# A change to a kernel

A Trainium2 kernel in Tile for eight cores. Each change is traced through the code before it is run; then its result is given, and at the end why.

## The inputs

From the reference program:

~~~python
D_MODEL = 2048
BATCH = 1
SEQ = 256
DEPTH = 1
CHUNK = 64
HEAD_DIM = 64
A_Q_HEADS = D_MODEL // 2 // HEAD_DIM
A_KV_HEADS = A_Q_HEADS // 8
A_GROUP = A_Q_HEADS // A_KV_HEADS
A_WINDOW = 128
A_WINDOW_CHUNKS = A_WINDOW // CHUNK
B_HEADS = D_MODEL // 2 // HEAD_DIM
B_LEFT_CHUNKS = 8
B_REL_CLIP = 256
T5_BUCKETS = 32
T5_MAX_DIST = 128
D_FF = -(-8 * D_MODEL // (3 * 256)) * 256
A_QW = A_Q_HEADS * HEAD_DIM
A_KVW = A_KV_HEADS * HEAD_DIM
B_W = B_HEADS * HEAD_DIM
IN_COLS = A_QW + 2 * A_KVW + 3 * B_W + 2 * D_MODEL
EPS = 1e-6
NEG = -1e30
kernel_name = 'hybrid_swa_sink_chunk_relbias_block'
_drawn_inputs = setup_float32
def setup_float32(seed: int = 0) -> dict:
    key = jax.random.key(0)
    ks = jax.random.split(key, 17)
    def nrm(k, shape, scale):
        return jax.random.normal(k, shape, jnp.float32) * scale
    return {
        'x': nrm(ks[0], (BATCH, SEQ, D_MODEL), 1.0),
        'norm_mix_g': 1.0 + nrm(ks[1], (DEPTH, D_MODEL), 0.02),
        'w_in': nrm(ks[2], (DEPTH, D_MODEL, IN_COLS), D_MODEL ** -0.5),
        'q_norm_a': 1.0 + nrm(ks[3], (DEPTH, HEAD_DIM), 0.02),
        'k_norm_a': 1.0 + nrm(ks[4], (DEPTH, HEAD_DIM), 0.02),
        'sink_a': nrm(ks[5], (DEPTH, A_Q_HEADS), 1.0),
        't5_bias': nrm(ks[6], (T5_BUCKETS, A_Q_HEADS), 0.3),
        'q_norm_b': 1.0 + nrm(ks[7], (DEPTH, HEAD_DIM), 0.02),
        'k_norm_b': 1.0 + nrm(ks[8], (DEPTH, HEAD_DIM), 0.02),
        'rel_bias_b': nrm(ks[9], (DEPTH, B_HEADS, 2 * B_REL_CLIP + 1), 0.3),
        'w_branch_a': nrm(ks[10], (DEPTH, A_QW, D_MODEL), A_QW ** -0.5),
        'w_branch_b': nrm(ks[11], (DEPTH, B_W, D_MODEL), B_W ** -0.5),
        'w_out': nrm(ks[12], (DEPTH, D_MODEL, D_MODEL), D_MODEL ** -0.5),
        'norm_ffn_g': 1.0 + nrm(ks[13], (DEPTH, D_MODEL), 0.02),
        'w_ffn_gate': nrm(ks[14], (DEPTH, D_MODEL, D_FF), D_MODEL ** -0.5),
        'w_ffn_up': nrm(ks[15], (DEPTH, D_MODEL, D_FF), D_MODEL ** -0.5),
        'w_ffn_down': nrm(ks[16], (DEPTH, D_FF, D_MODEL), D_FF ** -0.5),
    }
def setup_float32(seed=0):
    import zlib
    import numpy as np
    out = dict(_drawn_inputs(seed))
    spreads = {}
    factors = {'norm_mix_g': 8.0,
     'q_norm_a': 8.0,
     'k_norm_a': 8.0,
     'sink_a': 8.0,
     'q_norm_b': 8.0,
     'k_norm_b': 8.0,
     'norm_ffn_g': 3.788}
    for name, (base, spread) in spreads.items():
        noise = np.random.default_rng([zlib.crc32(name.encode()), seed]).standard_normal(out[name].shape)
        drawn = base * np.exp(spread * noise) if base else spread * noise
        out[name] = __import__('jax').numpy.asarray(drawn.astype(out[name].dtype))
    for name, factor in factors.items():
        out[name] = (out[name] * factor).astype(out[name].dtype)
    return out
def setup_inputs():
    return {k: jnp.asarray(v).astype(jnp.bfloat16) for k, v in setup_float32(0).items()}
~~~

## The kernel

This version passes the check below.

~~~python
import ml_dtypes
import numpy as np
import concourse.bass as bass
from concourse import mybir
AX = ("core_a", "core_b", "hbm")
BF = mybir.dt.bfloat16
F16 = mybir.dt.float16
F32 = mybir.dt.float32
I32 = mybir.dt.int32
ALU = mybir.AluOpType
ACT = mybir.ActivationFunctionType
XY = mybir.AxisListType
ET = mybir.EngineType
EPS = 1e-6
NEG = -1e30
def input_shard_spec():
    return {
        "w_branch_a": (None, None, AX),
        "w_branch_b": (None, None, AX),
        "w_out": (None, None, AX),
        "w_ffn_gate": (None, None, AX),
        "w_ffn_up": (None, None, AX),
        "w_ffn_down": (None, None, AX),
        "norm_ffn_g": (None, AX),
    }
def _bucket_onehot():
    rel = np.arange(-256, 128)
    nb, max_exact = 16, 8
    ret = (rel > 0).astype(np.int32) * nb
    n = np.abs(rel)
    large = max_exact + (
        np.log(np.maximum(n, 1) / max_exact) / np.log(128 / max_exact) * (nb - max_exact)
    ).astype(np.int32)
    large = np.minimum(large, nb - 1)
    b = ret + np.where(n < max_exact, n, large)
    return (b[None, :] == np.arange(32)[:, None]).astype(ml_dtypes.bfloat16)
def _masks():
    m = np.zeros((2, 128, 256), np.float32)
    m[0, :64, 192:] = NEG
    m[1, :64, 192:] = NEG
    m[1, :64, :64] = NEG
    m[1, 64:, :128] = NEG
    return m[:, ::-1].astype(ml_dtypes.bfloat16)
def kernel(tc, ins, outs):
    nc = tc.nc
    PE, DVE, AC, PL, SP = nc.tensor, nc.vector, nc.scalar, nc.gpsimd, nc.sync
    G = [list(range(8))]
    out = outs[0]
    eye = np.eye(128, dtype=np.float32)
    c_ident = nc.inline_tensor(
        np.concatenate([eye, eye[::-1]], 1).astype(ml_dtypes.bfloat16), name="c_ident"
    )
    c_onehot = nc.inline_tensor(_bucket_onehot(), name="c_onehot")
    c_masks = nc.inline_tensor(_masks(), name="c_masks")
    fl = np.zeros((8, 2), np.float32)
    fl[:4, 0] = 1.0
    fl[4:, 1] = 1.0
    c_flags = nc.inline_tensor(fl, name="c_flags")
    e_dram = nc.dram_tensor("e_dram", [4, 384], BF)
    def ids(e):
        pid = e.partition_id()
        a = pid // 4
        g = pid % 4
        return pid, a, g
    def within(v, lo, hi):
        return nc.s_assert_within(
            v, lo, hi,
            skip_runtime_bounds_check_because="one of the two terms is always zero: pid // 4 is 0 or 1",
        )
    sp_pid, sp_a, sp_g = ids(SP)
    offq = 1280 + sp_g * 256 - sp_a * 1280
    offk = (1 - sp_a) * (1280 + sp_g * 256) + 1024
    offv = (1 - sp_a) * (2304 + sp_g * 256) + 1024
    dv_pid, dv_a, dv_g = ids(DVE)
    win = ins["w_in"][0].rearrange("(k p) n -> p k n", p=128)
    x = ins["x"][0].rearrange("(t p) d -> p t d", p=128)
    sb = tc.sbuf_pool(name="sb", bufs=1)
    tmp = tc.sbuf_pool(name="tmp", bufs=2)
    ps = tc.psum_pool(name="ps", bufs=1)
    with sb as sb, tmp as tmp, ps as ps, tc.manual_schedule(engines={ET.PE, ET.SP, ET.DVE, ET.Activation}):
        def bank(tag="acc", dt=F32, shape=None, bufs=None):
            return ps.tile(
                shape or [128, 512], dt, tag=tag, name=tag,
                bufs=bufs or {"acc": 4, "tp": 2, "pd": 2}[tag],
            )
        oT_all = sb.tile([128, 8, 2, 256], BF, name="oT_all")
        mT_all = sb.tile([128, 8, 2, 256], BF, name="mT_all")
        hT_all = sb.tile([128, 8, 2, 256], BF, name="hT_all")
        ss_all = sb.tile([128, 8, 2], F32, name="ss_all")
        act_all = sb.tile([128, 5, 8, 256], BF, name="act_all")
        acth_all = sb.tile([128, 9, 256], BF, name="acth_all")
        out_all = sb.tile([128, 2, 8, 256], BF, name="out_all")
        shared = [oT_all, mT_all, hT_all, ss_all, act_all, acth_all, out_all]
        zt = sb.tile([128, 256], BF, name="zt")
        DVE.memset(zt[:], 0.0)
        wz = bank()
        for i in range(18):
            PE.matmul(wz[:, 0:256], zt[:, 0:128], zt[:], start=True, stop=True)
        onesb = sb.tile([128, 1], BF, name="onesb")
        DVE.memset(onesb[:], 1.0)
        onesf = sb.tile([128, 128], F32, name="onesf")
        DVE.memset(onesf[:], 1.0)
        warm = sb.tile([128, 1], F32, name="warm")
        DVE.memset(warm[:], 0.0)
        ident2 = sb.tile([128, 256], BF, name="ident2")
        AC.dma_start(out=ident2[:], in_=c_ident[:, :])
        ident = ident2[:, 0:128]
        flip = ident2[:, 128:256]
        par = sb.tile([16, 128], BF, name="par")
        AC.dma_start(out=par[:], in_=ins["norm_mix_g"][0].rearrange("(k p) -> k p", p=128))
        oneh = sb.tile([32, 384], BF, name="oneh")
        AC.dma_start(out=oneh[:], in_=c_onehot[:, :])
        AC.activation(warm[:], warm[:], ACT.Exp)
        xs = sb.tile([128, 2, 2048], BF, name="xs", tag="xs")
        for j in range(4):
            SP.dma_start(
                out=xs[:, :, j * 512 : (j + 1) * 512], in_=x[:, :, j * 512 : (j + 1) * 512]
            )
        wqkv = sb.tile([128, 3, 16, 256], BF, name="wqkv", tag="wqkv")
        def load_sec(s, off, k, n=4):
            return SP.dma_start(
                out=wqkv[:, s, k : k + n, :], in_=win[:, k : k + n, bass.ds(off, 256)]
            )
        load_sec(0, offk, 0)
        load_sec(0, offk, 4)
        flags = sb.tile([128, 2], F32, name="flags")
        SP.dma_start(
            out=flags[:], in_=c_flags[bass.ds(sp_pid, 1), :].partition_broadcast(128)
        )
        t5s = sb.tile([32, 4], BF, name="t5s")
        SP.dma_start(out=t5s[:], in_=ins["t5_bias"][:, bass.ds(sp_g * 4, 4)])
        load_sec(0, offk, 8)
        rbs = sb.tile([4, 384], BF, name="rbs")
        SP.dma_start(out=rbs[:], in_=ins["rel_bias_b"][0, bass.ds(sp_g * 4, 4), 0:384])
        load_sec(0, offk, 12)
        load_sec(1, offq, 0)
        load_sec(1, offq, 4)
        par2 = sb.tile([6, 128], BF, name="par2")
        for i, n in enumerate(("q_norm_a", "k_norm_a", "q_norm_b", "k_norm_b")):
            src = ins[n][0:1, :]
            dup = bass.AP(src.tensor, src.offset, [[64, 1], [0, 2], [1, 64]])
            PL.dma_start(
                out=par2[2 + i : 3 + i, :].rearrange("o (r d) -> o r d", r=2), in_=dup
            )
        PL.dma_start(out=par2[0:2, :], in_=ins["norm_ffn_g"][0].rearrange("(k p) -> k p", p=128))
        hds, kos, vos = [], [], []
        for j in range(4):
            hds.append(DVE.snap(within((1 - dv_a) * j + dv_a * (dv_g // 2), 0, 3)))
            kos.append(DVE.snap(within((1 - dv_a) * (64 * j) + dv_a * (dv_g // 2) * 64, 0, 192)))
            vos.append(
                DVE.snap(within((1 - dv_a) * (64 * j) + dv_a * (128 + (dv_g // 2) * 64), 0, 192))
            )
        touch = sb.tile([128, 8], BF, name="touch")
        DVE.tensor_copy(touch[:], zt[:, bass.ds(kos[0], 8)])
        tp = bank("tp", BF, [128, 1024])
        PE.transpose(tp[:, 0:16], par[:, :], ident[0:16, 0:16])
        prm = sb.tile([128, 16], F32, name="prm")
        DVE.tensor_copy(prm[:], tp[:, 0:16])
        xT = sb.tile([128, 16, 256], F16, name="xT")
        ssx = sb.tile([128, 2, 4], F32, name="ssx")
        prmb = prm[:].rearrange("p (k o) -> p k o", o=1)
        for q in range(8):
            tp = bank(("tp", "pd", "acc", "tp")[q % 4], BF, [128, 1024])
            for i in range(2):
                k = 2 * q + i
                for t in range(2):
                    PE.transpose(
                        tp[:, i * 256 + t * 128 : i * 256 + t * 128 + 128],
                        xs[:, t, k * 128 : (k + 1) * 128], ident,
                    )
            if q % 2 == 0:
                DVE.tensor_tensor(
                    xT[:, 2 * q : 2 * q + 2, :],
                    tp[:, 0:512].rearrange("p (k r) -> p k r", k=2),
                    prmb[:, 2 * q : 2 * q + 2, :].to_broadcast([128, 2, 256]), ALU.mult,
                )
            else:
                for i in range(2):
                    k = 2 * q + i
                    AC.activation(
                        xT[:, k, :], tp[:, i * 256 : (i + 1) * 256], ACT.Copy, scale=prm[:, k : k + 1]
                    )
        def squares():
            for j in range(4):
                for t in range(2):
                    junk = tmp.tile([128, 512], BF, name="junk", tag="junk%d" % t)
                    xj = xs[:, t, j * 512 : (j + 1) * 512]
                    if t == 0:
                        AC.activation(junk[:], xj, ACT.Square, accum_out=ssx[:, t, j : j + 1])
                    else:
                        DVE.scalar_tensor_tensor(
                            junk[:], xj, 1.0, xj, ALU.mult, ALU.mult, accum_out=ssx[:, t, j : j + 1]
                        )
        def rsqrt(dst, z, n):
            y = dst
            DVE.tensor_scalar(
                y.bitcast(I32), z.bitcast(I32), -0.5, float(0x5F3759DF), ALU.mult, ALU.add
            )
            for _ in range(2):
                a = tmp.tile([128, n], F32, name="nwt", tag="nwt%d" % n)
                DVE.tensor_mul(a[:], y, y)
                DVE.scalar_tensor_tensor(a[:], a[:], -0.5, z, ALU.mult, ALU.mult)
                DVE.scalar_tensor_tensor(y, a[:], 1.5, y, ALU.add, ALU.mult)
        def sect(s):
            p = bank()
            def part(k0, k1):
                for k in range(k0, k1):
                    for t in range(2):
                        PE.matmul(
                            p[:, t * 256 : (t + 1) * 256], xT[:, k, t * 128 : (t + 1) * 128],
                            wqkv[:, s, k, :], start=(k == 0 and t == 0), stop=(k == 15),
                            skip_group_check=True,
                        )
            return p, part
        def rnorm(p, nm):
            sq = tmp.tile([128, 512], BF, name="sq")
            AC.activation(sq[:], p[:], ACT.Square)
            ssq = sb.tile([128, 2, 4], F32, name="ssq" + nm)
            DVE.reduce_sum(ssq[:], sq[:].rearrange("p (t h d) -> p t h d", t=2, h=4), XY.X)
            z = sb.tile([128, 2, 4], F32, name="z" + nm)
            DVE.scalar_tensor_tensor(
                z[:], ssq[:], 1.0 / 64,
                epsx[:].rearrange("p (t o) -> p t o", o=1).to_broadcast([128, 2, 4]),
                ALU.mult, ALU.add,
            )
            r = sb.tile([128, 2, 4], F32, name="r" + nm)
            rsqrt(r[:].rearrange("p t h -> p (t h)"), z[:].rearrange("p t h -> p (t h)"), 8)
            return r
        def transposed(src, nm, gain):
            tp = bank("tp", F16, [128, 1024])
            for c in range(2):
                for t in range(2):
                    PE.transpose(
                        tp[:, c * 256 + t * 128 : c * 256 + (t + 1) * 128],
                        src[:, t, c * 128 : (c + 1) * 128], identh[:],
                    )
            o = sb.tile([128, 2, 256], F16, name=nm)
            v = tp[:, 0:512].rearrange("p (c r) -> p c r", c=2)
            if gain is None:
                DVE.tensor_copy(o[:], v)
            else:
                DVE.tensor_scalar(o[:], v, gain, None, ALU.mult)
            return o
        pk, kpart = sect(0)
        kpart(0, 8)
        t5f = sb.tile([32, 4], BF, name="t5f")
        DVE.tensor_scalar(t5f[:], t5s[:], flags[0:32, 1:2], None, ALU.mult)
        selb = sb.tile([4, 4], BF, name="selb")
        DVE.tensor_scalar(selb[:], ident[0:4, 0:4], flags[0:4, 0:1], None, ALU.mult)
        ep = bank()
        PE.matmul(ep[0:4, 0:384], t5f[:], oneh[:], start=True, stop=False)
        PE.matmul(ep[0:4, 0:384], selb[:], rbs[:], start=False, stop=True)
        es = sb.tile([4, 384], BF, name="es")
        DVE.tensor_copy(es[:], ep[0:4, 0:384])
        squares()
        SP.dma_start(out=e_dram[:, :], in_=es[:])
        load_sec(1, offq, 8)
        load_sec(1, offq, 12)
        maskt = sb.tile([128, 256], BF, name="maskt")
        SP.dma_start(
            out=maskt[:],
            in_=c_masks[bass.ds(sp_a, 1), :, :].rearrange("o p c -> (o p) c"),
        )
        sinkb = sb.tile([128, 4], BF, name="sinkb")
        SP.dma_start(
            out=sinkb[:], in_=ins["sink_a"][0:1, bass.ds(sp_g * 4, 4)].partition_broadcast(128)
        )
        load_sec(2, offv, 0)
        ub = sb.tile([128, 4, 257], BF, name="ub")
        SP.dma_start(
            out=ub[:, :, 0:256], in_=bass.AP(e_dram, 1, [[1, 128], [384, 4], [1, 256]])
        )
        for k in range(4, 16, 4):
            load_sec(2, offv, k)
        wg = sb.tile([128, 2, 16, 256], BF, name="wg", tag="wg")
        for s in range(2):
            off = 4352 + 2048 * s + sp_pid * 256
            for k in range(0, 16, 8):
                SP.dma_start(out=wg[:, s, k : k + 8, :], in_=win[:, k : k + 8, bass.ds(off, 256)])
        xres = sb.tile([128, 2, 256], BF, name="xres")
        SP.dma_start(out=xres[:], in_=x[:, :, bass.ds(sp_pid * 256, 256)])
        wbr = sb.tile([128, 16, 256], BF, name="wbr")
        for i, n in enumerate(("w_branch_b", "w_branch_a")):
            SP.dma_start(
                out=wbr[:, i * 8 : i * 8 + 8, :],
                in_=ins[n][0].rearrange("(k p) n -> p k n", p=128),
            )
        tp = bank("tp", BF, [128, 1024])
        PE.transpose(tp[:, 0:6], par2[:, :], ident[0:6, 0:6])
        prm2 = sb.tile([128, 6], F32, name="prm2")
        DVE.tensor_copy(prm2[:], tp[:, 0:6])
        kpart(8, 16)
        identh = sb.tile([128, 128], F16, name="identh")
        DVE.tensor_copy(identh[:], ident)
        msx = sb.tile([128, 2], F32, name="msx")
        DVE.reduce_sum(msx[:], ssx[:], XY.X)
        zx = sb.tile([128, 2], F32, name="zx")
        DVE.tensor_scalar(zx[:], msx[:], 1.0 / 2048, EPS, ALU.mult, ALU.add)
        epsx = sb.tile([128, 2], F32, name="epsx")
        DVE.tensor_scalar(epsx[:], zx[:], EPS, None, ALU.mult)
        gq = sb.tile([128, 4], F32, name="gq")
        DVE.scalar_tensor_tensor(gq[:, 0:1], prm2[:, 2:3], 0.125, prm2[:, 3:4], ALU.mult, ALU.mult)
        DVE.scalar_tensor_tensor(gq[:, 1:2], prm2[:, 4:5], 0.125, prm2[:, 5:6], ALU.mult, ALU.mult)
        DVE.tensor_mul(gq[:, 2:3], gq[:, 0:1], flags[:, 1:2])
        DVE.scalar_tensor_tensor(
            gq[:, 3:4], gq[:, 1:2], flags[:, 0:1], gq[:, 2:3], ALU.mult, ALU.add
        )
        gf = sb.tile([128, 2], F32, name="gf")
        DVE.tensor_scalar(gf[:], prm2[:, 0:2], 0.5, None, ALU.mult)
        twoI = sb.tile([128, 128], BF, name="twoI")
        DVE.tensor_scalar(twoI[:], ident, 2.0, None, ALU.mult)
        pq, qpart = sect(1)
        rk = rnorm(pk, "k")
        ksel = sb.tile([128, 2, 4, 64], F16, name="ksel")
        pkv = pk[:].rearrange("p (t n) -> p t n", t=2)
        for j in range(4):
            DVE.tensor_tensor(
                ksel[:, :, j, :], pkv[:, :, bass.ds(kos[j], 64)],
                rk[:, :, bass.ds(hds[j], 1)].to_broadcast([128, 2, 64]), ALU.mult,
            )
        qpart(0, 16)
        rx = sb.tile([128, 2], F32, name="rx")
        rsqrt(rx[:], zx[:], 2)
        dg = sb.tile([128, 2, 128], F32, name="dg")
        for t in range(2):
            DVE.tensor_scalar(dg[:, t, :], ident, rx[:, t : t + 1], None, ALU.mult)
        for j in range(4):
            PL.tensor_tensor(ub[:, j, 0:256], ub[:, j, 0:256], maskt[:], ALU.add)
        negb = sb.tile([128, 1], F32, name="negb")
        DVE.tensor_scalar(negb[:], flags[:, 0:1], NEG, None, ALU.mult)
        DVE.tensor_scalar(
            ub[:, :, 256:257].rearrange("p j o -> p (j o)"), sinkb[:], flags[:, 1:2], negb[:, 0:1],
            ALU.mult, ALU.add,
        )
        pv, vpart = sect(2)
        vpart(0, 2)
        kT = transposed(ksel[:].rearrange("p t h d -> p t (h d)"), "kT", None)
        rq = rnorm(pq, "q")
        qn = sb.tile([128, 8, 64], F16, name="qn")
        DVE.tensor_tensor(
            qn[:], pq[:].rearrange("p (a d) -> p a d", d=64),
            rq[:].rearrange("p t (h o) -> p (t h) o", o=1).to_broadcast([128, 8, 64]), ALU.mult,
        )
        vpart(2, 11)
        psS = []
        for j in range(4):
            p = bank("acc" if j < 2 else "pd")
            PE.matmul(p[:, 0:129], flip, ub[:, j, 128:257], start=True, stop=False, skip_group_check=True)
            PE.matmul(p[:, 129:386], flip, ub[:, j, :], start=False, stop=False, skip_group_check=True)
            psS.append(p)
            if j == 1:
                vpart(11, 13)
        qT = transposed(qn[:].rearrange("p (t h) d -> p t (h d)", t=2), "qT", gq[:, 3:4])
        vpart(13, 16)
        for j in range(4):
            p = psS[j]
            b0, c = (j % 2) * 64, j // 2
            q_, k_ = qT[b0 : b0 + 64, c, :], kT[b0 : b0 + 64, c, :]
            PE.matmul(p[:, 0:128], q_[:, 0:128], k_[:, 0:128], start=False, stop=True, skip_group_check=True)
            PE.matmul(p[:, 129:385], q_[:, 128:256], k_, start=False, stop=True, skip_group_check=True)
        P, ls = [], []
        vn = sb.tile([128, 2, 256], BF, name="vn")
        for t in range(2):
            AC.activation(
                vn[:, t, :], pv[:, t * 256 : (t + 1) * 256], ACT.Copy, scale=rx[:, t : t + 1]
            )
        def soft1(j):
            p = psS[j]
            nm = tmp.tile([128, 2], F32, name="nm", bufs=4)
            DVE.reduce_max(nm[:, 1:2], p[:, 129:386], XY.X)
            DVE.reduce_max(nm[:, 0:1], p[:, 0:129], XY.X)
            DVE.tensor_scalar(nm[:], nm[:], -1.0, None, ALU.mult)
            pt = sb.tile([128, 386], BF, name="P%d" % j)
            l = tmp.tile([128, 2], F32, name="l", bufs=4)
            AC.activation(pt[:, 0:129], p[:, 0:129], ACT.Exp, bias=nm[:, 0:1], accum_out=l[:, 0:1])
            AC.activation(pt[:, 129:386], p[:, 129:386], ACT.Exp, bias=nm[:, 1:2], accum_out=l[:, 1:2])
            P.append(pt)
            ls.append(l)
        def soft2(j):
            pt, l = P[j], ls[j]
            ri = tmp.tile([128, 2], F32, name="ri", bufs=4)
            DVE.reciprocal(ri[:], l[:])
            DVE.tensor_scalar(pt[:, 0:128], pt[:, 0:128], ri[:, 0:1], None, ALU.mult)
            DVE.tensor_scalar(pt[:, 129:385], pt[:, 129:385], ri[:, 1:2], None, ALU.mult)
        vsel = sb.tile([128, 2, 4, 64], BF, name="vsel")
        th = sb.tile([128, 2, 2, 256], F32, name="th", tag="th")
        Rx = sb.tile([128, 256], F32, name="Rx")
        def gate(s, m):
            p = bank()
            def part(k0, k1):
                for k in range(k0, k1):
                    PE.matmul(
                        p[:, 0:256], wg[:, s, k, m * 128 : (m + 1) * 128], xT[:, k, :],
                        start=(k == 0), stop=(k == 15),
                    )
            def fin():
                DVE.tensor_tensor(th[:, s, m, :], p[:, 0:256], Rx[:], ALU.mult)
                AC.activation(th[:, s, m, :], th[:, s, m, :], ACT.Tanh, scale=0.5)
            return part, fin
        PT = []
        def ptrans(j):
            tp = bank("tp", BF, [128, 1024])
            for i, o in enumerate((0, 129, 257)):
                PE.transpose(tp[:, i * 128 : (i + 1) * 128], P[j][:, o : o + 128], ident)
            o = sb.tile([128, 384], BF, name="PT%d" % j)
            DVE.tensor_copy(o[:], tp[:, 0:384])
            PT.append(o)
        oT = sb.tile([128, 2, 256], BF, name="oT")
        def attnv(c):
            po = bank()
            for jj in range(2):
                j = 2 * c + jj
                o_ = po[jj * 64 : jj * 64 + 64, :]
                PE.matmul(o_[:, 0:128], vsel[:, 0, j, :], PT[j][:, 0:128], start=True, stop=True)
                PE.matmul(o_[:, 128:256], vsel[:, 0, j, :], PT[j][:, 128:256], start=True, stop=False)
                PE.matmul(o_[:, 128:256], vsel[:, 1, j, :], PT[j][:, 256:384], start=False, stop=True)
            return DVE.tensor_copy(oT[:, c, :], po[:, 0:256])
        cc_cm = tc.collective(
            replica_groups=G, shared_outs=[t[:] for t in shared], sems=20
        )
        with cc_cm as cc:
            nsem = [0]
            def bcast(dst, src, pat):
                s = cc.sems[nsem[0]]
                nsem[0] += 1
                n = cc.remote_dma_broadcast_einops(dst, src, remote_sem=s, repeat=pat)
                cc.wait_inc(s, n, acquire=[dst])
            g00, f00 = gate(0, 0)
            soft1(0)
            soft1(1)
            g00(0, 8)
            pr = bank()
            for t in range(2):
                PE.matmul(pr[:, t * 128 : (t + 1) * 128], onesf[:], dg[:, t, :], start=True, stop=True)
            DVE.tensor_copy(Rx[:], pr[:, 0:256])
            g00(8, 16)
            soft2(0)
            soft1(2)
            for j in range(4):
                DVE.tensor_copy(vsel[:, :, j, :], vn[:, :, bass.ds(vos[j], 64)])
            ptrans(0)
            soft2(1)
            soft1(3)
            g10, f10 = gate(1, 0)
            g10(0, 6)
            ptrans(1)
            soft2(2)
            g10(6, 10)
            attnv(0)
            bcast(oT_all[:, :, 0, :], oT[:, 0, :], "R p r -> S p R r")
            f00()
            g10(10, 16)
            ptrans(2)
            soft2(3)
            g01, f01 = gate(0, 1)
            g01(0, 6)
            ptrans(3)
            g01(6, 9)
            o_done = attnv(1)
            bcast(oT_all[:, :, 1, :], oT[:, 1, :], "R p r -> S p R r")
            f10()
            g01(9, 16)
            f01()
            g11, f11 = gate(1, 1)
            g11(0, 16)
            f11()
            def after(dma, inst):
                tc.add_manual_dep(
                    dma.ins, inst.ins.name,
                    mybir.DependencyInfo(mybir.DependencyClass.Sync, mybir.DependencyReason.DATA),
                    reason="exchange goes into the DMA queues before the later weights",
                )
            wo = sb.tile([128, 16, 256], BF, name="wo", tag="xs")
            wor = ins["w_out"][0].rearrange("(k p) n -> p k n", p=128)
            gr = ins["w_ffn_gate"][0].rearrange("(k p) n -> p k n", p=128)
            ur = ins["w_ffn_up"][0].rearrange("(k p) n -> p k n", p=128)
            for k in range(0, 16, 8):
                SP.dma_start(out=wo[:, k : k + 8, :], in_=wor[:, k : k + 8, :])
            wgt0 = sb.tile([128, 16, 256], BF, name="wgt0")
            wmid = sb.tile([128, 16, 768], BF, name="wmid")
            wup1 = sb.tile([128, 16, 384], BF, name="wup1", tag="wg")
            def load_wgt0(k):
                return SP.dma_start(out=wgt0[:, k : k + 4, :], in_=gr[:, k : k + 4, 0:256])
            after(load_wgt0(0), o_done)
            mT = sb.tile([128, 2, 256], BF, name="mT")
            for m in range(2):
                pb, pa = bank(), bank()
                def br(p, lo, c, first, last):
                    for i in range(4):
                        PE.matmul(
                            p[:, 0:256], wbr[:, (lo + i) * 2 + c, m * 128 : (m + 1) * 128],
                            oT_all[:, lo + i, c, :], start=(first and i == 0), stop=(last and i == 3),
                        )
                br(pb, 0, 0, True, False)
                br(pa, 4, 0, True, False)
                br(pa, 4, 1, False, True)
                br(pb, 0, 1, False, True)
                tb = tmp.tile([128, 256], F32, name="tb")
                ta = tmp.tile([128, 256], F32, name="ta")
                DVE.scalar_tensor_tensor(ta[:], th[:, 0, m, :], 1.0, pa[:, 0:256], ALU.add, ALU.mult)
                DVE.scalar_tensor_tensor(tb[:], th[:, 1, m, :], 1.0, pb[:, 0:256], ALU.add, ALU.mult)
                m_done = DVE.tensor_add(mT[:, m, :], ta[:], tb[:])
                bcast(mT_all[:, :, m, :], mT[:, m, :], "R p r -> S p R r")
                if m == 0:
                    after(load_wgt0(4), m_done)
                else:
                    after(load_wgt0(8), m_done)
                    load_wgt0(12)
            hg = sb.tile([128, 2, 256], BF, name="hg")
            hhi = sb.tile([128, 2, 256], BF, name="hhi")
            hlo = sb.tile([128, 2, 256], BF, name="hlo")
            sqh = sb.tile([128, 2, 256], BF, name="sqh")
            ph = [bank(), bank()]
            for m in range(2):
                for t in range(2):
                    PE.matmul(
                        ph[m][:, t * 128 : (t + 1) * 128], xres[:, t, m * 128 : (m + 1) * 128], twoI[:],
                        start=(t == 0), stop=False, skip_group_check=True,
                    )
            for half in range(2):
                for m in range(2):
                    for c in range(8):
                        PE.matmul(
                            ph[m][:, 0:256], wo[:, c * 2 + half, m * 128 : (m + 1) * 128],
                            mT_all[:, c, half, :], start=False, stop=(half == 1 and c == 7),
                            skip_group_check=True,
                        )
            for m in range(2):
                h_done = DVE.tensor_scalar(
                    hg[:, m, :], ph[m][:, 0:256], gf[:, m : m + 1], None, ALU.mult
                )
                bcast(hT_all[:, :, m, :], hg[:, m, :], "R p r -> S p R r")
                AC.activation(sqh[:, m, :], ph[m][:, 0:256], ACT.Square, scale=0.5)
                AC.copy(hhi[:, m, :], ph[m][:, 0:256])
            pss = bank()
            for t in range(2):
                for m in range(2):
                    PE.matmul(
                        pss[:, t : t + 1], sqh[:, m, t * 128 : (t + 1) * 128], onesb[:, 0:1],
                        start=(m == 0), stop=(m == 1),
                    )
            ssl = sb.tile([128, 2], F32, name="ssl")
            DVE.tensor_copy(ssl[:], pss[:, 0:2])
            bcast(ss_all[:], ssl[:], "R p t -> S p R t")
            for m in range(2):
                DVE.tensor_sub(hlo[:, m, :], ph[m][:, 0:256], hhi[:, m, :])
            for k in range(0, 16, 4):
                d = SP.dma_start(out=wmid[:, k : k + 4, 320:768], in_=gr[:, k : k + 4, 256:704])
                if k == 0:
                    after(d, h_done)
            for k in range(0, 16, 4):
                SP.dma_start(out=wmid[:, k : k + 4, 0:320], in_=ur[:, k : k + 4, 0:320])
            for k in range(0, 16, 4):
                SP.dma_start(out=wup1[:, k : k + 4, :], in_=ur[:, k : k + 4, 320:704])
            pds = []
            for t in range(2):
                pd = bank("pd")
                pds.append(pd)
                for m in range(2):
                    for i, h_ in enumerate((hhi, hlo)):
                        PE.matmul(
                            pd[:, m * 128 : (m + 1) * 128], h_[:, m, t * 128 : (t + 1) * 128], ident,
                            start=(i == 0 and m == 0), stop=False, skip_group_check=True,
                        )
            wd = sb.tile([128, 44, 256], BF, name="wd", tag="wqkv")
            wdf = ins["w_ffn_down"][0].rearrange("(c r) n -> c r n", r=704)
            def load_wd(part):
                if part == 0:
                    for c in range(8):
                        SP.dma_start(
                            out=wd[:, c * 5 : c * 5 + 2, :],
                            in_=wdf[c, 0:256].rearrange("(i p) n -> p i n", p=128),
                        )
                    for par_ in range(2):
                        SP.dma_start(
                            out=wd[par_ * 64 : par_ * 64 + 64, 40:44, :],
                            in_=ins["w_ffn_down"][0].rearrange("(s q r) n -> q r s n", q=2, r=704)[
                                par_, 256:320
                            ],
                        )
                else:
                    for c in range(8):
                        SP.dma_start(
                            out=wd[:, c * 5 + 2 : c * 5 + 5, :],
                            in_=wdf[c, 320:704].rearrange("(i p) n -> p i n", p=128),
                        )
            zh = sb.tile([128, 2], F32, name="zh")
            ssh = sb.tile([128, 2], F32, name="ssh")
            DVE.reduce_sum(ssh[:], ss_all[:].rearrange("p r t -> p t r"), XY.X)
            DVE.tensor_scalar(zh[:], ssh[:], 1.0 / 2048, EPS, ALU.mult, ALU.add)
            rh = sb.tile([128, 2], F32, name="rh")
            rsqrt(rh[:], zh[:], 2)
            Rh = sb.tile([128, 256], F32, name="Rh")
            dh = sb.tile([128, 2, 128], F32, name="dh")
            for t in range(2):
                DVE.tensor_scalar(dh[:, t, :], ident, rh[:, t : t + 1], None, ALU.mult)
            def proj(jobs, order):
                ps_, n = [j_[0] for j_ in jobs], len(order)
                cnt = 0
                for grp in order:
                    for p, w, c0 in jobs:
                        for i, (c, half) in enumerate(grp):
                            PE.matmul(
                                p[:, 0:256], w[:, c * 2 + half, c0 : c0 + 128], hT_all[:, c, half, :],
                                start=(cnt == 0 and i == 0), stop=(cnt == n - 1 and i == len(grp) - 1),
                            )
                    cnt += 1
            by_half = [[(c, h) for c in range(8)] for h in range(2)]
            by_chunk = [[(c, h) for c in (2 * q, 2 * q + 1) for h in range(2)] for q in range(4)]
            whole = [[(c, h) for h in range(2) for c in range(8)]]
            def silu(p, nm, lo=0):
                a = tmp.tile([128, 256], F32, name="pg")
                t_ = tg[:, nm, :]
                DVE.tensor_tensor(a[lo:], p[lo:, 0:256], Rh[lo:], ALU.mult)
                AC.activation(t_[lo:], a[lo:], ACT.Tanh, scale=0.5)
                PL.tensor_tensor(a[lo:], a[lo:], Rh[lo:], ALU.mult)
                DVE.scalar_tensor_tensor(t_[lo:], t_[lo:], 1.0, a[lo:], ALU.add, ALU.mult)
                return t_
            tg = sb.tile([128, 6, 256], F32, name="tg", tag="th")
            def finish_act(m, a, pu_):
                at = sb.tile([128, 256], BF, name="act%d" % m)
                d = DVE.tensor_tensor(at[:], pu_[:, 0:256], a, ALU.mult)
                bcast(act_all[:, m, :, :], at[:], "R p r -> S p R r")
                return d
            pg0, pg1 = bank(), bank()
            proj([(pg0, wgt0, 0), (pg1, wgt0, 128)], by_half)
            prh = bank()
            for t in range(2):
                PE.matmul(
                    prh[:, t * 128 : (t + 1) * 128], onesf[:], dh[:, t, :], start=True, stop=True
                )
            DVE.tensor_copy(Rh[:], prh[:, 0:256])
            a0, a1 = silu(pg0, 0), silu(pg1, 1)
            pg2, pg3, pg4 = bank(), bank(), bank()
            proj([(pg2, wmid, 384), (pg3, wmid, 512), (pg4, wmid, 640)], by_chunk)
            a2, a3, a4 = silu(pg2, 2), silu(pg3, 3), silu(pg4, 4)
            pu0, pu1, px = bank(), bank(), bank()
            proj([(pu0, wmid, 0), (pu1, wmid, 128), (px, wmid, 256)], by_chunk)
            finish_act(0, a0, pu0)
            finish_act(1, a1, pu1)
            load_wd(0)
            ax = silu(px, 5, 64)
            ath = sb.tile([64, 256], BF, name="acth")
            DVE.tensor_tensor(ath[:], px[0:64, 0:256], ax[64:128], ALU.mult)
            bcast(acth_all[0:64, 1:9, :], ath[:], "R p r -> S p R r")
            bcast(acth_all[64:128, 0:8, :], ath[:], "R p r -> S p R r")
            load_wd(1)
            for m, a in ((2, a2), (3, a3), (4, a4)):
                pu_ = bank()
                proj([(pu_, wup1, (m - 2) * 128)], whole)
                finish_act(m, a, pu_)
            for t in range(2):
                pd = pds[t]
                ra = slice(t * 128, (t + 1) * 128)
                seq = [(act_all[:, i, c, ra], c * 5 + i) for i in range(2) for c in range(8)]
                seq += [(acth_all[:, 1 + 2 * s, ra], 40 + s) for s in range(4)]
                seq += [(act_all[:, i, c, ra], c * 5 + i) for i in range(2, 5) for c in range(8)]
                for n, (l_, w_) in enumerate(seq):
                    PE.matmul(
                        pd[:, 0:256], l_, wd[:, w_, :], start=False, stop=(n == 43), skip_group_check=True
                    )
                ot = sb.tile([128, 256], BF, name="ot%d" % t)
                AC.activation(ot[:], pd[:, 0:256], ACT.Copy, scale=0.5)
                step = 128 if t == 0 else 32
                for r0 in range(0, 128, step):
                    rr = slice(r0, r0 + step)
                    bcast(out_all[rr, t, :, :], ot[rr, :], "R p n -> S p R n")
                for r0 in range(0, 128, step):
                    rr = slice(r0, r0 + step)
                    (AC if t == 1 and (r0 // step) % 2 else SP).dma_start(
                        out=out[0, t * 128 + r0 : t * 128 + r0 + step, :],
                        in_=out_all[rr, t, :, :].rearrange("p r n -> p (r n)"),
                    )
~~~

## The check

Each version is built for the chip and then run in the instruction-level simulator with its race detector on. The run must end, and the outputs must be finite and agree with the reference within bounds. A version can fail by a data race, a semaphore race, a deadlock, NaN or inf, wrong values, a read of memory that it has not written, or a refusal by the build. The simulator fills memory that was never written with NaN and refuses most reads of bytes that still belong to an earlier tile. Tile gives a tile its slot at its first write; tiles of one tag take their slots in the order in which the code first writes them, while other ready work may be reordered; a deadlock over slots is found when the kernel is built.

## Change 1, to the kernel above

~~~diff
--- before.py
+++ after.py
@@ -72,6 +72,7 @@
     offk = (1 - sp_a) * (1280 + sp_g * 256) + 1024
     offv = (1 - sp_a) * (2304 + sp_g * 256) + 1024
     dv_pid, dv_a, dv_g = ids(DVE)
+    pl_pid, pl_a, pl_g = ids(PL)
     win = ins["w_in"][0].rearrange("(k p) n -> p k n", p=128)
     x = ins["x"][0].rearrange("(t p) d -> p t d", p=128)
     sb = tc.sbuf_pool(name="sb", bufs=1)
@@ -94,7 +95,7 @@
         zt = sb.tile([128, 256], BF, name="zt")
         DVE.memset(zt[:], 0.0)
         wz = bank()
-        for i in range(18):
+        for i in range(13):
             PE.matmul(wz[:, 0:256], zt[:, 0:128], zt[:], start=True, stop=True)
         onesb = sb.tile([128, 1], BF, name="onesb")
         DVE.memset(onesb[:], 1.0)
@@ -148,7 +149,7 @@
             hds.append(DVE.snap(within((1 - dv_a) * j + dv_a * (dv_g // 2), 0, 3)))
             kos.append(DVE.snap(within((1 - dv_a) * (64 * j) + dv_a * (dv_g // 2) * 64, 0, 192)))
             vos.append(
-                DVE.snap(within((1 - dv_a) * (64 * j) + dv_a * (128 + (dv_g // 2) * 64), 0, 192))
+                PL.snap(within((1 - pl_a) * (64 * j) + pl_a * (128 + (pl_g // 2) * 64), 0, 192))
             )
         touch = sb.tile([128, 8], BF, name="touch")
         DVE.tensor_copy(touch[:], zt[:, bass.ds(kos[0], 8)])
@@ -243,16 +244,16 @@
             return o
         pk, kpart = sect(0)
         kpart(0, 8)
+        squares()
         t5f = sb.tile([32, 4], BF, name="t5f")
-        DVE.tensor_scalar(t5f[:], t5s[:], flags[0:32, 1:2], None, ALU.mult)
+        PL.tensor_scalar(t5f[:], t5s[:], flags[0:32, 1:2], None, ALU.mult)
         selb = sb.tile([4, 4], BF, name="selb")
-        DVE.tensor_scalar(selb[:], ident[0:4, 0:4], flags[0:4, 0:1], None, ALU.mult)
+        PL.tensor_scalar(selb[:], ident[0:4, 0:4], flags[0:4, 0:1], None, ALU.mult)
         ep = bank()
         PE.matmul(ep[0:4, 0:384], t5f[:], oneh[:], start=True, stop=False)
         PE.matmul(ep[0:4, 0:384], selb[:], rbs[:], start=False, stop=True)
         es = sb.tile([4, 384], BF, name="es")
         DVE.tensor_copy(es[:], ep[0:4, 0:384])
-        squares()
         SP.dma_start(out=e_dram[:, :], in_=es[:])
         load_sec(1, offq, 8)
         load_sec(1, offq, 12)
@@ -291,7 +292,7 @@
         DVE.tensor_copy(prm2[:], tp[:, 0:6])
         kpart(8, 16)
         identh = sb.tile([128, 128], F16, name="identh")
-        DVE.tensor_copy(identh[:], ident)
+        PL.tensor_copy(identh[:], ident)
         msx = sb.tile([128, 2], F32, name="msx")
         DVE.reduce_sum(msx[:], ssx[:], XY.X)
         zx = sb.tile([128, 2], F32, name="zx")
@@ -299,16 +300,24 @@
         epsx = sb.tile([128, 2], F32, name="epsx")
         DVE.tensor_scalar(epsx[:], zx[:], EPS, None, ALU.mult)
         gq = sb.tile([128, 4], F32, name="gq")
-        DVE.scalar_tensor_tensor(gq[:, 0:1], prm2[:, 2:3], 0.125, prm2[:, 3:4], ALU.mult, ALU.mult)
-        DVE.scalar_tensor_tensor(gq[:, 1:2], prm2[:, 4:5], 0.125, prm2[:, 5:6], ALU.mult, ALU.mult)
-        DVE.tensor_mul(gq[:, 2:3], gq[:, 0:1], flags[:, 1:2])
-        DVE.scalar_tensor_tensor(
+        PL.tensor_scalar(gq[:, 0:1], prm2[:, 2:3], 0.125, prm2[:, 3:4], ALU.mult, ALU.mult)
+        PL.tensor_scalar(gq[:, 1:2], prm2[:, 4:5], 0.125, prm2[:, 5:6], ALU.mult, ALU.mult)
+        PL.tensor_tensor(gq[:, 2:3], gq[:, 0:1], flags[:, 1:2], ALU.mult)
+        PL.tensor_scalar(
             gq[:, 3:4], gq[:, 1:2], flags[:, 0:1], gq[:, 2:3], ALU.mult, ALU.add
         )
         gf = sb.tile([128, 2], F32, name="gf")
-        DVE.tensor_scalar(gf[:], prm2[:, 0:2], 0.5, None, ALU.mult)
+        PL.tensor_scalar(gf[:], prm2[:, 0:2], 0.5, None, ALU.mult)
         twoI = sb.tile([128, 128], BF, name="twoI")
-        DVE.tensor_scalar(twoI[:], ident, 2.0, None, ALU.mult)
+        PL.tensor_scalar(twoI[:], ident, 2.0, None, ALU.mult)
+        negb = sb.tile([128, 1], F32, name="negb")
+        PL.tensor_scalar(negb[:], flags[:, 0:1], NEG, None, ALU.mult)
+        PL.tensor_scalar(
+            ub[:, :, 256:257].rearrange("p j o -> p (j o)"), sinkb[:], flags[:, 1:2], negb[:, 0:1],
+            ALU.mult, ALU.add,
+        )
+        for j in range(4):
+            PL.tensor_tensor(ub[:, j, 0:256], ub[:, j, 0:256], maskt[:], ALU.add)
         pq, qpart = sect(1)
         rk = rnorm(pk, "k")
         ksel = sb.tile([128, 2, 4, 64], F16, name="ksel")
@@ -319,19 +328,6 @@
                 rk[:, :, bass.ds(hds[j], 1)].to_broadcast([128, 2, 64]), ALU.mult,
             )
         qpart(0, 16)
-        rx = sb.tile([128, 2], F32, name="rx")
-        rsqrt(rx[:], zx[:], 2)
-        dg = sb.tile([128, 2, 128], F32, name="dg")
-        for t in range(2):
-            DVE.tensor_scalar(dg[:, t, :], ident, rx[:, t : t + 1], None, ALU.mult)
-        for j in range(4):
-            PL.tensor_tensor(ub[:, j, 0:256], ub[:, j, 0:256], maskt[:], ALU.add)
-        negb = sb.tile([128, 1], F32, name="negb")
-        DVE.tensor_scalar(negb[:], flags[:, 0:1], NEG, None, ALU.mult)
-        DVE.tensor_scalar(
-            ub[:, :, 256:257].rearrange("p j o -> p (j o)"), sinkb[:], flags[:, 1:2], negb[:, 0:1],
-            ALU.mult, ALU.add,
-        )
         pv, vpart = sect(2)
         vpart(0, 2)
         kT = transposed(ksel[:].rearrange("p t h d -> p t (h d)"), "kT", None)
@@ -341,6 +337,11 @@
             qn[:], pq[:].rearrange("p (a d) -> p a d", d=64),
             rq[:].rearrange("p t (h o) -> p (t h) o", o=1).to_broadcast([128, 8, 64]), ALU.mult,
         )
+        rx = sb.tile([128, 2], F32, name="rx")
+        rsqrt(rx[:], zx[:], 2)
+        dg = sb.tile([128, 2, 128], F32, name="dg")
+        for t in range(2):
+            PL.tensor_scalar(dg[:, t, :], ident, rx[:, t : t + 1], None, ALU.mult)
         vpart(2, 11)
         psS = []
         for j in range(4):
@@ -364,6 +365,9 @@
             AC.activation(
                 vn[:, t, :], pv[:, t * 256 : (t + 1) * 256], ACT.Copy, scale=rx[:, t : t + 1]
             )
+        vsel = sb.tile([128, 2, 4, 64], BF, name="vsel")
+        for j in range(4):
+            PL.tensor_copy(vsel[:, :, j, :], vn[:, :, bass.ds(vos[j], 64)])
         def soft1(j):
             p = psS[j]
             nm = tmp.tile([128, 2], F32, name="nm", bufs=4)
@@ -382,7 +386,6 @@
             DVE.reciprocal(ri[:], l[:])
             DVE.tensor_scalar(pt[:, 0:128], pt[:, 0:128], ri[:, 0:1], None, ALU.mult)
             DVE.tensor_scalar(pt[:, 129:385], pt[:, 129:385], ri[:, 1:2], None, ALU.mult)
-        vsel = sb.tile([128, 2, 4, 64], BF, name="vsel")
         th = sb.tile([128, 2, 2, 256], F32, name="th", tag="th")
         Rx = sb.tile([128, 256], F32, name="Rx")
         def gate(s, m):
@@ -426,43 +429,38 @@
                 n = cc.remote_dma_broadcast_einops(dst, src, remote_sem=s, repeat=pat)
                 cc.wait_inc(s, n, acquire=[dst])
             g00, f00 = gate(0, 0)
-            soft1(0)
-            soft1(1)
-            g00(0, 8)
+            g10, f10 = gate(1, 0)
+            for j in range(4):
+                soft1(j)
+            g00(0, 16)
             pr = bank()
             for t in range(2):
                 PE.matmul(pr[:, t * 128 : (t + 1) * 128], onesf[:], dg[:, t, :], start=True, stop=True)
-            DVE.tensor_copy(Rx[:], pr[:, 0:256])
-            g00(8, 16)
+            AC.copy(Rx[:], pr[:, 0:256])
+            g10(0, 16)
             soft2(0)
-            soft1(2)
-            for j in range(4):
-                DVE.tensor_copy(vsel[:, :, j, :], vn[:, :, bass.ds(vos[j], 64)])
+            soft2(1)
+            g01, f01 = gate(0, 1)
+            g01(0, 8)
             ptrans(0)
-            soft2(1)
-            soft1(3)
-            g10, f10 = gate(1, 0)
-            g10(0, 6)
+            soft2(2)
+            g01(8, 12)
             ptrans(1)
-            soft2(2)
-            g10(6, 10)
+            soft2(3)
+            g01(12, 14)
             attnv(0)
             bcast(oT_all[:, :, 0, :], oT[:, 0, :], "R p r -> S p R r")
-            f00()
-            g10(10, 16)
             ptrans(2)
-            soft2(3)
-            g01, f01 = gate(0, 1)
-            g01(0, 6)
+            g01(14, 16)
             ptrans(3)
-            g01(6, 9)
+            g11, f11 = gate(1, 1)
+            g11(0, 3)
             o_done = attnv(1)
             bcast(oT_all[:, :, 1, :], oT[:, 1, :], "R p r -> S p R r")
+            f00()
             f10()
-            g01(9, 16)
             f01()
-            g11, f11 = gate(1, 1)
-            g11(0, 16)
+            g11(3, 16)
             f11()
             def after(dma, inst):
                 tc.add_manual_dep(
@@ -482,49 +480,51 @@
             def load_wgt0(k):
                 return SP.dma_start(out=wgt0[:, k : k + 4, :], in_=gr[:, k : k + 4, 0:256])
             after(load_wgt0(0), o_done)
+            for k in range(4, 16, 4):
+                load_wgt0(k)
             mT = sb.tile([128, 2, 256], BF, name="mT")
+            pba = [(bank(), bank()) for m in range(2)]
+            def br(m, which, lo, c, first, last):
+                for i in range(4):
+                    PE.matmul(
+                        pba[m][which][:, 0:256], wbr[:, (lo + i) * 2 + c, m * 128 : (m + 1) * 128],
+                        oT_all[:, lo + i, c, :], start=(first and i == 0), stop=(last and i == 3),
+                    )
             for m in range(2):
-                pb, pa = bank(), bank()
-                def br(p, lo, c, first, last):
-                    for i in range(4):
-                        PE.matmul(
-                            p[:, 0:256], wbr[:, (lo + i) * 2 + c, m * 128 : (m + 1) * 128],
-                            oT_all[:, lo + i, c, :], start=(first and i == 0), stop=(last and i == 3),
-                        )
-                br(pb, 0, 0, True, False)
-                br(pa, 4, 0, True, False)
-                br(pa, 4, 1, False, True)
-                br(pb, 0, 1, False, True)
+                br(m, 0, 0, 0, True, False)
+                br(m, 1, 4, 0, True, False)
+            for m in range(2):
+                br(m, 1, 4, 1, False, True)
+                br(m, 0, 0, 1, False, True)
+                pb, pa = pba[m]
                 tb = tmp.tile([128, 256], F32, name="tb")
                 ta = tmp.tile([128, 256], F32, name="ta")
                 DVE.scalar_tensor_tensor(ta[:], th[:, 0, m, :], 1.0, pa[:, 0:256], ALU.add, ALU.mult)
                 DVE.scalar_tensor_tensor(tb[:], th[:, 1, m, :], 1.0, pb[:, 0:256], ALU.add, ALU.mult)
                 m_done = DVE.tensor_add(mT[:, m, :], ta[:], tb[:])
                 bcast(mT_all[:, :, m, :], mT[:, m, :], "R p r -> S p R r")
-                if m == 0:
-                    after(load_wgt0(4), m_done)
-                else:
-                    after(load_wgt0(8), m_done)
-                    load_wgt0(12)
+            def load_gb(k):
+                return SP.dma_start(out=wmid[:, k : k + 4, 320:768], in_=gr[:, k : k + 4, 256:704])
+            after(load_gb(0), m_done)
+            load_gb(4)
             hg = sb.tile([128, 2, 256], BF, name="hg")
             hhi = sb.tile([128, 2, 256], BF, name="hhi")
             hlo = sb.tile([128, 2, 256], BF, name="hlo")
             sqh = sb.tile([128, 2, 256], BF, name="sqh")
-            ph = [bank(), bank()]
+            ph = [bank("tp", F32, [128, 512]), bank("tp", F32, [128, 512])]
             for m in range(2):
                 for t in range(2):
                     PE.matmul(
                         ph[m][:, t * 128 : (t + 1) * 128], xres[:, t, m * 128 : (m + 1) * 128], twoI[:],
                         start=(t == 0), stop=False, skip_group_check=True,
                     )
-            for half in range(2):
-                for m in range(2):
-                    for c in range(8):
-                        PE.matmul(
-                            ph[m][:, 0:256], wo[:, c * 2 + half, m * 128 : (m + 1) * 128],
-                            mT_all[:, c, half, :], start=False, stop=(half == 1 and c == 7),
-                            skip_group_check=True,
-                        )
+            for m, half, cs in ((0, 0, range(8)), (1, 0, range(3)), (0, 1, range(8)), (1, 0, range(3, 8)), (1, 1, range(8))):
+                for c in cs:
+                    PE.matmul(
+                        ph[m][:, 0:256], wo[:, c * 2 + half, m * 128 : (m + 1) * 128],
+                        mT_all[:, c, half, :], start=False, stop=(half == 1 and c == 7),
+                        skip_group_check=True,
+                    )
             for m in range(2):
                 h_done = DVE.tensor_scalar(
                     hg[:, m, :], ph[m][:, 0:256], gf[:, m : m + 1], None, ALU.mult
@@ -544,10 +544,8 @@
             bcast(ss_all[:], ssl[:], "R p t -> S p R t")
             for m in range(2):
                 DVE.tensor_sub(hlo[:, m, :], ph[m][:, 0:256], hhi[:, m, :])
-            for k in range(0, 16, 4):
-                d = SP.dma_start(out=wmid[:, k : k + 4, 320:768], in_=gr[:, k : k + 4, 256:704])
-                if k == 0:
-                    after(d, h_done)
+            after(load_gb(8), h_done)
+            load_gb(12)
             for k in range(0, 16, 4):
                 SP.dma_start(out=wmid[:, k : k + 4, 0:320], in_=ur[:, k : k + 4, 0:320])
             for k in range(0, 16, 4):
@@ -634,7 +632,7 @@
             pg2, pg3, pg4 = bank(), bank(), bank()
             proj([(pg2, wmid, 384), (pg3, wmid, 512), (pg4, wmid, 640)], by_chunk)
             a2, a3, a4 = silu(pg2, 2), silu(pg3, 3), silu(pg4, 4)
-            pu0, pu1, px = bank(), bank(), bank()
+            pu0, pu1, px = bank("tp", F32, [128, 512]), bank("tp", F32, [128, 512]), bank()
             proj([(pu0, wmid, 0), (pu1, wmid, 128), (px, wmid, 256)], by_chunk)
             finish_act(0, a0, pu0)
             finish_act(1, a1, pu1)
~~~

### Trace

1. The diff in order.
- Pool ids `pl_pid, pl_a, pl_g` are added.
- Warm-up matmuls drop from 18 to 13 (`wz`).
- `vos` is snapped on Pool.
- `squares()` moves ahead of the `ep` work.
- `t5f`, `selb`, `identh`, `gq`, `gf`, `twoI`, `negb` and `ub[:, :, 256:257]` move to Pool, and the mask add moves earlier.
- `rx`/`dg` move after `qn`, with `dg` on Pool.
- `vsel` moves to Pool right after `vn`.
- The gate, softmax and attention order is rewritten (tags acc and tp, and `Rx` through Activation).
- `wgt0` and `wmid` loads are re-timed.
- The branch matmuls go through `pba` (four acc tiles).
- `ph`, `pu0` and `pu1` move to tag tp.

2. Warm-up: `wz` is written with `start=True, stop=True` and never read, so 13 trips leave the same state as 18.

3. Pool operands: can any new Pool instruction touch PSUM, which the Trainium skill's PSUM page forbids? `t5f` reads `t5s` and `flags`. `selb`, `identh`, `twoI` and `dg` read `ident`, plus `flags` or `rx`. `gq` and `gf` read `prm2`, an SBUF copy made by `DVE.tensor_copy(prm2[:], tp[:, 0:6])`. `vsel` reads `vn`. All are SBUF tiles, and the former `scalar_tensor_tensor` forms became `tensor_scalar` with `[128,1]` scalars. Values: `gq[:, 0:1]` is prm2[2]·0.125·prm2[3], the same product. Closed.

4. Pool register: `vos[j]` on core 5 (a=1, g=1) is 0 + 128 + 0 = 128; on core 2 with j=3 it is 192. Both lie within 0..192, and the value is snapped on the engine that now uses it. The last slice is 192..255 of 256 columns. Closed.

5. First writes after the moves: `rx` comes from `rsqrt(rx[:], zx[:], 2)` ahead of its readers `dg` and `vn`. `zx` is written before `epsx`. `negb` precedes the sentinel write. `ub` columns 0:256 are loaded from `e_dram` earlier in the code, and column 256 is disjoint from the mask add. `vsel` follows `vn`. No unwritten read.

6. Acc slots up to the scores. `bufs` gives `"acc": 4`. The order of first writes is wz, the q=2 and q=6 transposes, pk, ep, pq, pv, psS0, psS1. At psS1 the live tiles are pq, pv, psS0 and psS1, pk being freed by the `ksel` multiplies; pq is freed by `qn`. So g00 takes pq's slot, giving pv, psS0, psS1, g00: four. Closed.

7. Early gates. `g00(0, 16)` fills g00. `pr` needs a fifth tile, and pv is released by the two `vn` activations, which stand earlier on Activation. `g10(0, 16)` needs another, and `soft1(0)` releases psS0 on DVE and Activation. Neither waits on a later PE instruction. `g01(0, 8)` takes psS1's slot. Now live: g00, pr, g10, g01. `AC.copy(Rx[:], pr[:, 0:256])` comes after the exps in code order and releases pr.

8. `attnv(0)`: its `po = bank()` is acc and takes pr's slot. Live: g00, g10, g01, po0. `DVE.tensor_copy(oT[:, c, :], po[:, 0:256])` with c=0 is placed after `soft2(3)` and depends only on matmuls already issued, so it releases po0.

9. `g11(0, 3)` then makes g11's first write, taking po0's slot. Live: g00, g10, g01, g11. Has any gate been released? A gate's only reader is in `fin`: `DVE.tensor_tensor(th[:, s, m, :], p[:, 0:256], Rx[:], ALU.mult)`. The calls `f00()`, `f10()`, `f01()` all stand after `o_done = attnv(1)`, and `f11()` is later still. None is released, so four of four slots are held.

10. `attnv(1)` calls `bank()` again: tag acc, a fifth live tile. Its first matmul, `PE.matmul(o_[:, 0:128], vsel[:, 0, j, :], ...)`, must wait until one of g00, g10, g01, g11 is released. Could DVE run `f00` first? The block is under `tc.manual_schedule(engines={ET.PE, ET.SP, ET.DVE, ET.Activation})`, so DVE follows code order. The DVE copy of `oT[:, 1, :]` from po1 precedes the DVE multiply of `f00`. That copy needs po1's matmuls, the matmuls need a slot, the slot needs `f00`, and `f00` stands behind the copy. The cycle is closed.

11. Does the old order carry the same count? There `f00()` stands before `g10(10, 16)` and before `g01`. At `attnv(1)` the live tiles are g10, g01 and po1, with g11 not yet begun: three. The new order adds both the held g00 and the early g11, so the excess comes from this rewrite. Could g11 avoid holding a slot until later? A slot is taken at first write, and `g11(0, 3)` is that write, ahead of po1 on PE.

12. Tag tp: `ptrans(0)` to `ptrans(3)` each release through a DVE copy to `PT`; `ph` takes two slots afterwards and releases through `hlo`, `hhi` and `sqh`; `pu0` and `pu1` follow. A [128, 512] F32 tile is 2 KiB, the same as [128, 1024] BF. No cycle here.

13. Branch part: `pba` names four acc tiles, all first written while no other acc tile would be live once `f11` ran; `ph` uses tp, so the count fits at four. `load_gb(0)`, (4), (8), (12) cover `wmid` columns 320:768 for all 16 rows before `proj` reads them. `wgt0` rows 4 to 15 are loaded by the new loop. The split of `wo` matmuls covers c 0..7 for each (m, half): m=1, half 0 is 0..2 then 3..7. Sound.

14. Weighing: operands, values and coverage hold. The acc tag needs five simultaneous slots at `attnv(1)` with four available, and the release is behind the waiter on DVE, on every core and schedule. The forecast is a deadlock over slots, found when the kernel is built.

Verdict before the run: it deadlocks (chance of passing: 4 in 100).

### Result

The version deadlocked.

~~~text
concourse.bass_interp.DeadlockException: Deadlock detected!
Tile acc_647 (needed by I-648, InstMatmult from kernel.py::417) is waiting for a slot of tag 'acc' (without tag= or offset=, a tile's tag is its name) of pool 'ps' (bufs=4); all of that tag's slots are held by acc_506, acc_507, acc_584, acc_643.
If the tiles on a line above must be live at the same time, raise bufs= for their tag or give some of them another tag.
Core 0, ins I-649, InstMatmult from kernel.py::418 deadlocked waiting for instruction I-648, InstMatmult from kernel.py::417 to start in instruction I-649
Core 0, ins I-650, InstMatmult from kernel.py::419 deadlocked waiting for instruction I-649, InstMatmult from kernel.py::418 to start in instruction I-650
Core 0, ins I-650, InstMatmult from kernel.py::419 deadlocked waiting for instruction I-648, InstMatmult from kernel.py::417 to start in instruction I-650
Core 0, ins I-651, InstMatmult from kernel.py::417 deadlocked waiting for instruction I-648, InstMatmult from kernel.py::417 to start in instruction I-651
Core 0, ins I-651, InstMatmult from kernel.py::417 deadlocked waiting for instruction I-650, InstMatmult from kernel.py::419 to start in instruction I-651
Core 0, ins I-652, InstMatmult from kernel.py::418 deadlocked waiting for instruction I-648, InstMatmult from kernel.py::417 to start in instruction I-652
Core 0, ins I-652, InstMatmult from kernel.py::418 deadlocked waiting for instruction I-650, InstMatmult from kernel.py::419 to start in instruction I-652
Core 0, ins I-653, InstMatmult from kernel.py::419 deadlocked waiting for instruction I-648, InstMatmult from kernel.py::417 to start in instruction I-653
Core 0, ins I-653, InstMatmult from kernel.py::419 deadlocked waiting for instruction I-652, InstMatmult from kernels/tile_own_b
~~~

## Trying a fix

Step 10 found this fault: acc_647 is po1 of `attnv(1)`, I-648 its first matmul on core 0. Holders acc_506 and acc_507 are g00 and g10, acc_584 is g01, acc_643 is g11. Placing `f00()` before `attnv(1)` frees g00 and keeps the early `g11(0, 3)`.

~~~diff
--- before.py
+++ after.py
@@ -456,7 +456,7 @@
             g11, f11 = gate(1, 1)
             g11(0, 3)
+            f00()
             o_done = attnv(1)
             bcast(oT_all[:, :, 1, :], oT[:, 1, :], "R p r -> S p R r")
-            f00()
             f10()
             f01()
~~~

The multiply of `f00` needs g00 and `Rx`, both complete without po1, and now precedes the po1 copy on DVE. At po1 the live acc tiles are g10, g01, g11 and po1: four of four. No tile or space is added. The four `pba` tiles follow releases by `f10`, `f01`, `f11` and the po1 copy; later acc and tp counts also fit. The remaining risk is a fault in the moved Pool work that the deadlock hid. Chance of passing: 90 in 100.

The patched version passed the check.

The pass confirms that releasing g00 before `attnv(1)` breaks the cycle, with the moved Pool work in place; the patched version was not run on a chip. The patch cures the fault and keeps `g11(0, 3)` early. It gives up one part of the new order: the po1 copy and its broadcast now stand behind the `f00` multiply on DVE. By the count, starting g11 after `attnv(1)` would also fit, but no run tested it.

## Why change 1 failed

The rule that decides the case: a tile takes its slot at its first write, and when all of its tag's slots are held, the instructions that free them must not all stand, on a manually scheduled engine, behind one that needs the waiting tile. It follows from the check's description, `tc.manual_schedule` and the message. Before the change, `f00()` ran before `g01`, and `g11` began after `attnv(1)`, so a slot was left for po1.

On a chip. The build stops while the instructions are being ordered, so no program exists and nothing reaches a chip.

On a chip. The build stops while the instructions are being ordered, so no program exists and nothing reaches a chip.

The trace in hindsight. Steps 9 and 10 decided it, and the message confirms their count. Step 11's old count, g10, g01 and po1, recounts to three. The patched version moves only `f00()` and passes, so the check also bears out what steps 3 to 5, 12 and 13 found sound: the Pool operands, the moved first writes, the tp tiles and the branch banks. No step rested on left-out lines.

To carry over. When a reorder starts more PSUM accumulations before their draining instructions, count the tiles of that tag live at each first write against `bufs`, and check whether the release stands behind the waiter, or behind anything that depends on it, on a manually scheduled engine.
